# A change to a kernel

A Trainium2 kernel in raw Bass. Each change is traced through the code before it is run; then its result is given, and at the end why.

## The inputs

From the reference program:

~~~python
D_MODEL = 2048
BATCH = 1
SEQ = 256
DEPTH = 2
DEC_BATCH = 8
DEC_SEQ = 16
PAST_LEN = 128
CHUNK = 64
N_EVEN = (DEPTH + 1) // 2
N_ODD = DEPTH // 2
EPS = 1e-6
A_HEADS = 4
A_WIDTH = D_MODEL
A_HEAD_DIM = A_WIDTH // A_HEADS
GMLP_CHUNK = 128
B_HEADS = 8
B_DK = D_MODEL // B_HEADS
B_DV = D_MODEL // B_HEADS
B_WIDTH = B_HEADS * B_DV
ROPE_BASE = 10000.0
C_HEADS = 8
C_DK = D_MODEL // C_HEADS
C_DV = 2 * C_DK
C_WIDTH = C_HEADS * C_DV
GLA_RANK = 16
GLA_GATE_NORM = 16.0
GLA_BLOCK = 16
E_SPLITS = [A_WIDTH, A_WIDTH, A_WIDTH, B_HEADS * B_DK, B_HEADS * B_DK, B_WIDTH, B_WIDTH]
E_IN = sum(E_SPLITS)
E_MIX = A_WIDTH + B_WIDTH
O_SPLITS = [C_HEADS * C_DK, C_HEADS * C_DK, C_WIDTH, C_WIDTH, GLA_RANK]
O_IN = sum(O_SPLITS)
O_MIX = C_WIDTH
kernel_name = 'streaming_gmlp_retnet_gla_adaln'
_drawn_inputs = setup_inputs
def setup_inputs(seed: int = 0) -> dict:
    key = jax.random.key(seed)
    ks = jax.random.split(key, 24)
    f32 = jnp.float32
    nrm = lambda k, shape, s: jax.random.normal(k, shape, f32) * s
    return {
        'x_prompt': nrm(ks[0], (BATCH, SEQ, D_MODEL), 1.0),
        'x_sample': nrm(ks[1], (DEC_BATCH, DEC_SEQ, D_MODEL), 1.0),
        'state_ret': nrm(ks[2], (N_EVEN, DEC_BATCH, B_HEADS, B_DK, B_DV), B_DK ** -0.5),
        'state_gla': nrm(ks[3], (N_ODD, DEC_BATCH, C_HEADS, C_DK, C_DV), C_DK ** -0.5),
        'c_prompt': nrm(ks[4], (BATCH, D_MODEL), 1.0),
        'c_sample': nrm(ks[5], (DEC_BATCH, D_MODEL), 1.0),
        'norm_g': 1.0 + nrm(ks[6], (DEPTH, D_MODEL), 0.02),
        'w_mod': nrm(ks[7], (DEPTH, D_MODEL, 3 * D_MODEL), D_MODEL ** -0.5),
        'b_mod': nrm(ks[8], (DEPTH, 3 * D_MODEL), 0.02),
        'w_in_e': nrm(ks[9], (N_EVEN, D_MODEL, E_IN), D_MODEL ** -0.5),
        'gmlp_ln_g': 1.0 + nrm(ks[10], (N_EVEN, A_WIDTH), 0.02),
        'gmlp_ws': nrm(ks[11], (N_EVEN, A_HEADS, GMLP_CHUNK, GMLP_CHUNK), GMLP_CHUNK ** -0.5),
        'gmlp_bs': 1.0 + nrm(ks[12], (N_EVEN, A_HEADS, GMLP_CHUNK), 0.02),
        'ret_norm_g': 1.0 + nrm(ks[13], (N_EVEN, B_DV), 0.02),
        'w_out_e': nrm(ks[14], (N_EVEN, E_MIX, D_MODEL), E_MIX ** -0.5),
        'w_in_o': nrm(ks[15], (N_ODD, D_MODEL, O_IN), D_MODEL ** -0.5),
        'w_gk2': nrm(ks[16], (N_ODD, GLA_RANK, C_HEADS * C_DK), GLA_RANK ** -0.5),
        'b_gk': nrm(ks[17], (N_ODD, C_HEADS * C_DK), 0.02),
        'gla_norm_g': 1.0 + nrm(ks[18], (N_ODD, C_DV), 0.02),
        'w_out_o': nrm(ks[19], (N_ODD, O_MIX, D_MODEL), O_MIX ** -0.5),
        'final_g': 1.0 + nrm(ks[20], (D_MODEL,), 0.02),
    }
def setup_inputs(seed=0):
    import zlib
    import numpy as np
    out = dict(_drawn_inputs(seed))
    spreads = {}
    factors = {'gmlp_ln_g': 23.303,
     'gmlp_bs': 19.395,
     'ret_norm_g': 27.508,
     'b_gk': 4.852,
     'gla_norm_g': 100.645,
     'final_g': 23.025}
    for name, (base, spread) in spreads.items():
        noise = np.random.default_rng([zlib.crc32(name.encode()), seed]).standard_normal(out[name].shape)
        drawn = base * np.exp(spread * noise) if base else spread * noise
        out[name] = __import__('jax').numpy.asarray(drawn.astype(out[name].dtype))
    for name, factor in factors.items():
        out[name] = (out[name] * factor).astype(out[name].dtype)
    return out
~~~

## The kernel

This version passes the check below. Parts that the changes do not touch are left out, as marked.

~~~python
from contextlib import ExitStack
import numpy as np
import concourse.bass as bass
from concourse import mybir
from concourse.alu_op_type import AluOpType as ALU
F32 = mybir.dt.float32
F32R = mybir.dt.float32r
U8 = mybir.dt.uint8
ACT = mybir.ActivationFunctionType
P = 128
D = 2048
KT = D // P
NB = 8
LS = 16
NT = 3
NTOK = NT * P
SMP = 2 * P
W = 512
PAST = 128
A_HEADS, B_HEADS, C_HEADS = 4, 8, 8
# ... lines 21 to 28 left out
NSLOT = 4
GK = 2
LEAD = 16
# ... lines 32 to 37 left out
G_GATE = (0, 3)
GROUP = [(0, 8), (1, 0), (1, 4), (1, 8)]
# ... lines 40 to 66 left out
def build(nc, a, consts, outs):
# ... lines 68 to 76 left out
    with ExitStack() as ctx:
# ... lines 78 to 83 left out
        acc = bank("acc", [P, NT, W])
        T = [bank("turn0", [P, W]), bank("turn1", [P, W])]
        SC = bank("scores", [P, W])
        OB = [bank("mixed0", [P, W]), bank("mixed1", [P, W])]
        raw = [sb(f"raw{j}", [P, GK, W]) for j in range(NSLOT)]
        whi = [sb(f"whi{j}", [P, GK, W], F32R) for j in range(NSLOT)]
        wlo = [sb(f"wlo{j}", [P, GK, W], F32R) for j in range(NSLOT)]
        hT = [sb("hT_hi", [P, KT, NTOK], F32R), sb("hT_lo", [P, KT, NTOK], F32R)]
# ... lines 92 to 95 left out
        modT = sb("modT", [P, 2 * KT, NC9])
# ... lines 97 to 114 left out
        diag = carve(0, NT, P)
        modsb, gb = carve(7680, W), carve(8192, W)
        vrow, vecT = carve(5632, P), carve(10006, P)
        XB = [SC, OB[1]]
        PB = [SC, OB[1], T[0], T[1]]
# ... lines 120 to 122 left out
        hp, hs4 = carve(5776, 4, SMP), carve(6800, 4, P)
# ... lines 124 to 153 left out
        eb, bend = carve(256, KH, NB), carve(272, KH)
        qkTc = carve(276, 2 * KH, NTOK)
        onc = carve(276, NT, W)
        bb = carve(1812, KH, NTOK)
        ktok = carve(1812, NT, DK)
        qd, kd = carve(2580, KH, NTOK), carve(3348, KH, NTOK)
        lev = [carve(4116, KH, 2 * P), carve(4628, KH, 2 * P)]
        pstc = carve(4116, KH, DVC)
        ee = carve(5140, KH, NTOK)
# ... lines 163 to 165 left out
        flat = [t[:, :, :].rearrange("p a b -> p (a b)")[:, 0:KT * RANK].rearrange("p (k c) -> p k c", k=KT) for t in yT]
        wlr = flat
        fin_g = carve(2580, D)
        out_tmp = {"gm": carve(5120, NT, W), "rt": carve(3216, NT, W), "gl": carve(276, NT, W)}
        out_g = {"gm": carve(6656, 2, W), "rt": carve(5776, 2, W), "last rt": carve(4752, 2, W), "gl": carve(7444, 2, W)}
        edge_g = {"rt": carve(0, 2, W), "gl": carve(5140, 2, W)}
# ... lines 172 to 178 stand in the diff
            gl_const lrw_in lrw_hi lrw_done lrT_full ones_done lrT_hi lrT_done gkw_in gkw_hi gkw_done gk_full gk_ln
            gk_done rp_done op_done dif_done exp_done dec_done lev_used kt_full kt_done edge_in fg_in final_done y_out""".split()
        s = {n: sem(n) for n in names}
        raw_in = [sem(f"raw_in{j}") for j in range(NSLOT)]
        acc_out = [sem(f"acc_out{t}") for t in range(NT)]
# ... lines 184 to 187 left out
        def at_least(eng, sm, n):
            if not isinstance(n, int) or n > 0:
                eng.wait_ge(sm, n)
        def acc_ready(eng, t, ai, r, j=3):
            if t < 2:
                eng.wait_ge(s["acc_full"], 2 * ai + t + 1)
            else:
                eng.wait_ge(s["w_used"], 4 * r + (j + 1 + LEAD))
# ... lines 196 to 286 left out
        def _(sp):
# ... lines 288 to 316 left out
            def load_group(nb):
                i, k = group_of(nb)
                layer, p = GROUP[i]
# ... lines 320 to 368 left out
            def out(kind, pn, kb, r, ai, yi, oi, edge, before, behind=False):
                layer = int(kind == "gl")
                for j in range(NSLOT):
                    load(r, j, wo[layer][:, bass.ds(kb + GK * j, GK), bass.ds(pn * W, W)])
            def finish():
# ... lines 374 to 380 left out
                sp.wait_ge(s["va_out"], 16 * A_HEADS)
# ... lines 382 to 388 left out
        def _(pool):
            def start():
# ... lines 391 to 394 left out
                pool.drain()
# ... lines 396 to 407 left out
                for b in range(NB):
                    pool.dma_start(ws_diag[LS * b:LS * b + LS, :, LS * b:LS * b + LS],
                                   a["gmlp_ws"][0, :, 0:LS, 0:LS].rearrange("h t s -> t h s")).then_inc(s["ws_in"], 16)
                    pool.dma_start(bsT[LS * b:LS * b + LS, 1, :],
                                   a["gmlp_bs"][0, :, 0:LS].rearrange("h t -> t h")).then_inc(s["bs_in"], 16)
                pool.dma_start(bsT[:, 0, :], a["gmlp_bs"][0].rearrange("h t -> t h")).then_inc(s["bs_in"], 16)
                gate_bias(0)
            def rsqrt(n, t0=0, t1=NT):
                pool.wait_ge(s["ms_done"], n)
                pool.tensor_tensor(rstd[:, t0:t1], ms[:, t0:t1], neg_half[:, t0:t1], ALU.pow).then_inc(s["rstd_done"], 1)
            def low(layer, k):
                pool.wait_ge(s["hT_hi_done"], layer * KT + k + 1 + layer)
                pool.tensor_tensor(hT[1][:, k, :], hf[k % 2], hT[0][:, k, :].bitcast(F32),
                                   ALU.subtract).then_inc(s["hT_done"], 1)
            def modulation():
                rsqrt(1)
                for k in range(KT):
                    low(0, k)
            def gate_bias(n):
                layer, p = GROUP[G_GATE[n]]
                if n:
                    pool.wait_ge(s["gate_out"], 64 * n)
                for j in range(4):
                    pool.dma_start(gb[32 * j:32 * j + 32, :], b_m[layer, (p + j) * W:(p + j) * W + W].partition_broadcast(32))\
                        .then_inc(s["gb_in"], 16)
            def gate_store(n):
                layer, _ = GROUP[G_GATE[n]]
                pool.wait_ge(s["sel_done"], N_FIRST + G_GATE[n] + 1)
                for j in range(4):
                    pool.dma_start(gate_dram[layer, :, j * W:j * W + W], gb[32 * j:32 * j + NC9, :])\
# ... lines 438 to 440 left out
            def products(ai, y, gate_tile):
                for t in range(NT):
                    pool.wait_ge(acc_out[t], ai + LEAD)
                    pool.tensor_tensor(y[:, t, :], y[:, t, :], gate_tile(t), ALU.mult).then_inc(s["y_done"], 1)
# ... lines 445 to 458 left out
            def out(kind, pn, kb, r, ai, yi, oi, edge, before, behind=False):
                layer = int(kind == "gl")
# ... lines 461 to 468 left out
                pool.wait_ge(s["gate_out"], 64 * (layer + 1))
                pool.wait_ge(s["yb_full"], yi)
                pool.wait_ge(acc_out[2], ai + LEAD)
# ... lines 472 to 479 left out
                for t in range(NT):
                    pool.wait_ge(acc_out[t], ai + 1 + LEAD)
                    xs = x[:, t, bass.ds(pn * W, W)]
                    pool.tensor_tensor(xs, xs, out_tmp[kind][:, t, :], ALU.add).then_inc(s["x_added"], 1)
            def ret_setup():
                pool.wait_ge(s["x_added"], NT * O_RT + LEAD)
                pool.wait_ge(s["mix_done"], NT * A_HEADS + LEAD)
# ... lines 487 to 521 left out
            def ret(h, r, ai, oi, before, mid):
# ... lines 523 to 535 left out
                if isinstance(h, int) and h == B_HEADS - 1:
                    for g, c0, landed in ((out_g["last rt"], 0, s["g_in"]), (edge_g["rt"], 3 * W, s["edge_in"])):
                        pool.dma_start(g[:, 0, :], gate_dram[0, 0, c0:c0 + W].partition_broadcast(P)).then_inc(landed, 16)
                        pool.dma_start(g[:, 1, :], gate_dram[0, 1:NC9, c0:c0 + W]
                                       .rearrange("b (o n) -> b o n", o=1).to_broadcast([NB, LS, W])).then_inc(landed, 16)
# ... lines 541 to 549 left out
                pool.dma_start(gkw[0:RANK, :], a["w_gk2"][0, :, bass.ds(h * DK, DK)]).then_inc(s["gkw_in"], 16)
                pool.dma_start(gkw[RANK:RANK + 1, :], a["b_gk"][:, bass.ds(h * DK, DK)]).then_inc(s["gkw_in"], 16)
            def gla(h, r, ai, oi, before, mid, first):
                for c in range(NST):
                    st_load(gla_piece, st_g, h, c, 2)
                if first:
# ... lines 556 to 566 stand in the diff
                        low(1, k)
                    gate_weights(0)
                if mid:
                    mid()
                    ai = ai + 4
                pool.wait_ge(s["dec_done"], h * 5 + 1)
                apart(pool)
                spread_q(qd[:, :, SMP:NTOK])
# ... lines 575 to 602 left out
        def _(act):
            def split(r, j):
                jj, rr = (j + AHEAD) % NSLOT, r + (j + AHEAD) // NSLOT
                act.wait_ge(raw_in[jj], 32 * rr + (32 - 32 * R_RT))
                act.wait_ge(s["w_used"], 4 * r + j + LEAD)
                act.activation(whi[jj][:, :, :], raw[jj][:, :, :], ACT.Copy).then_inc(s["hi_ready"], 1)
# ... lines 609 to 611 left out
            def split_main(n):
# ... lines 613 to 616 left out
                if n >= NSLOT:
                    act.wait_ge(s["w_used"], n - NSLOT + 1 + LEAD)
                act.activation(whi[n % NSLOT][:, :, :], main_raw(n), ACT.Copy).then_inc(s["hi_ready"], 1)
            def start():
                act.wait_ge(s["cT_full"], 1)
                act.activation(cth, SC[:, 0:KT * NC9].rearrange("p (k c) -> p k c", k=KT), ACT.Tanh,
                               scale=0.5).then_inc(s["th_done"], 1)
                act.wait_ge(s["vec_full"], 1)
                act.activation(vecT, OB[0][:, 0:P], ACT.Copy).then_inc(s["vec_done"], 1)
            def panel_out(q):
                act.wait_ge(s["mod_used"], NBATCH * q + NBATCH)
                at_least(act, s["sel_full"], q)
                act.activation(modsb, T[q % 2][:, :], ACT.Copy).then_inc(s["modsb_done"], 1)
            def group_out(i):
                act.wait_ge(s["mod_used"], group_end(i))
                act.wait_ge(s["sel_full"], N_FIRST + i - 1)
                act.activation(modsb, T[0][:, :], ACT.Copy).then_inc(s["modsb_done"], 1)
            def prompt(layer, k):
                act.wait_ge(s["xT_full"], layer * KT + k + 1 + layer)
                if not layer:
                    at_least(act, s["hT_done"], k - 1)
                elif k >= 6:
                    act.wait_ge(s["hT_done"], KT + k)
                act.activation(hf[k % 2][:, 0:SMP], XB[k % 2][:, 0:SMP], ACT.Identity,
                               scale=modT[:, KT + k, 0:1], bias=modT[:, k, 0:1]).then_inc(s["h_prompt"], 1)
            def high(layer, k):
                act.wait_ge(s["h_done"], KT + k - 2 if layer else k + 1)
                act.activation(hT[0][:, k, :], hf[k % 2], ACT.Copy).then_inc(s["hT_hi_done"], 1)
            def modulation():
                panel_out(0)
                for m in range(2, 8):
                    k0 = 4 * (m // 2 - 1)
                    if m % 2 == 0:
# ... lines 650 to 654 left out
                        if m in (4, 6):
                            act.wait_ge(s["wsT_full"], m // 2 - 1)
                            act.activation(wsT_all[:, :, m // 2 - 2, :],
                                           OB[0][:, :].rearrange("p (h t) -> p h t", h=A_HEADS),
                                           ACT.Copy).then_inc(s["wsT_done"], 1)
# ... lines 660 to 768 left out
            def gla(h, r, ai, oi, before, mid, first):
                def gates():
# ... lines 771 to 773 left out
                    act.drain()
                    act.activation(ee, ee, ACT.Exp, scale=-1.0)
                    act.drain()
                    act.activation(ee, ee, ACT.Ln, bias=1.0).then_inc(s["gk_ln"], 1)
# ... lines 778 to 791 left out
                for t in range(NT):
                    acc_ready(act, t, ai, r + 1)
                    act.activation(vc[:, t, :], acc[:, t, :], ACT.Copy).then_inc(acc_out[t], 1)
                if first:
                    gates()
                def factors():
# ... lines 798 to 806 left out
                    act.drain()
# ... lines 808 to 810 left out
                    act.activation(eb, bb[:, :, SMP:NTOK].rearrange("p k (b l) -> p k b l", l=LS)[:, :, :, LS - 1],
                                   ACT.Exp, scale=GATE).then_inc(s["exp_done"], 1)
# ... lines 813 to 841 left out
                act.activation(koc, T[1][:, 0:DK], ACT.Copy, scale=parity[:, 1:2]).then_inc(s["kt_done"], 1)
                split(r + 3, 2)
                split(r + 3, 3)
                for t in range(NT):
                    acc_ready(act, t, ai + 1, r + 3)
                    act.activation(vc[:, t, :], acc[:, t, :], ACT.Copy).then_inc(acc_out[t], 1)
                split(r + 4, 0)
                act.wait_ge(s["o_full"], h * 2 + (2 * B_HEADS + 1))
                for t in range(2):
                    act.activation(onc[:, t, :], OB[t][:, :], ACT.Copy).then_inc(s["op_done"], 1)
                for kt in range(KH):
                    act.wait_ge(s["pst_full"], h * KH + (B_HEADS + kt + 1))
                    act.activation(pstc[:, kt, :], T[kt][:, :], ACT.Copy).then_inc(s["pst_done"], 1)
# ... lines 855 to 857 left out
                for t in range(NT):
# ... lines 859 to 861 left out
                    act.activation(wc[t], acc[:, t, :], ACT.Tanh, scale=0.5).then_inc(s["z_tanh"], 1)
            def gate_high(h):
                act.wait_ge(s["gkw_in"], h * 32 + 32)
                for p in (0, 32):
                    last = act.activation(gk3[p:p + RANK + 1, :], gkw[0:RANK + 1, :], ACT.Copy)
                last.then_inc(s["gkw_hi"], 1)
            def first_tiles(r):
# ... lines 869 to 886 stand in the diff
                    high(1, 2 * g)
                    high(1, 2 * g + 1)
                    split(r + (g - 1) // NSLOT, (g - 1) % NSLOT)
                split(r + 1, 3)
                act.wait_ge(s["lrT_full"], 1)
                act.wait_ge(s["ones_done"], 1)
                for p in (0, 64):
                    last = act.activation(lr3[p:p + RANK, :], OB[0][0:RANK, 0:NTOK], ACT.Copy)
# ... lines 895 to 897 left out
            def level_exp(n):
                w = 64 << n
                v = lev[n % 2].rearrange("p k (n w) -> p k n w", w=w)
                for kt in range(KH):
                    act.activation(v[:, kt, :, 0:w // 2], v[:, kt, :, 0:w // 2], ACT.Exp, scale=-GATE)
                    last = act.activation(v[:, kt, :, w // 2:w], v[:, kt, :, w // 2:w], ACT.Exp, scale=GATE)
# ... lines 904 to 907 left out
        def _(dve):
            def split(r, j):
                jj, rr = (j + AHEAD) % NSLOT, r + (j + AHEAD) // NSLOT
                dve.wait_ge(s["hi_ready"], 4 * rr + (jj + 1))
                dve.tensor_tensor(wlo[jj][:, :, :], raw[jj][:, :, :], whi[jj][:, :, :].bitcast(F32),
                                  ALU.subtract).then_inc(s["lo_ready"], 1)
# ... lines 914 to 916 left out
            def split_main(n):
                j = n % NSLOT
                dve.wait_ge(s["hi_ready"], n + 1)
                dve.tensor_tensor(wlo[j][:, :, :], main_raw(n), whi[j][:, :, :].bitcast(F32),
                                  ALU.subtract).then_inc(s["lo_ready"], 1)
            def start():
# ... lines 923 to 928 left out
                dve.drain()
                dve.tensor_scalar(cT[:, :, 0:NC9], cTf, 0.5, None, ALU.mult).then_inc(s["cT_done"], 1)
# ... lines 931 to 934 left out
            def norm(pieces, src, n, scale=None, between=None):
                aggregate(pieces, src)
                dve.tensor_tensor(sq, mean_var[:, :, 0], mean_var[:, :, 0], ALU.mult)
                dve.drain()
                dve.tensor_tensor(ms, sq, mean_var[:, :, 1], ALU.add)
                dve.drain()
                if scale is not None:
                    dve.tensor_tensor(ms, ms, scale, ALU.mult)
                    dve.drain()
                dve.tensor_scalar(ms, ms, EPS, None, ALU.add).then_inc(s["ms_done"], 1)
# ... lines 945 to 947 left out
            def aggregate(pieces, src):
# ... lines 949 to 952 left out
                dve.drain()
                for t in range(NT):
                    dve.bn_aggr(small[:, 2 * t:2 * t + 2], stats[:, t, 0:pieces, :])
                dve.drain()
            def tile_norm(t0, t1, n, between=None):
                dve.drain()
                for t in range(t0, t1):
                    dve.bn_aggr(small[:, 2 * t:2 * t + 2], stats[:, t, 0:4, :])
                dve.drain()
                dve.tensor_tensor(sq[:, t0:t1], mean_var[:, t0:t1, 0], mean_var[:, t0:t1, 0], ALU.mult)
                dve.drain()
                dve.tensor_tensor(ms[:, t0:t1], sq[:, t0:t1], mean_var[:, t0:t1, 1], ALU.add)
                dve.drain()
                dve.tensor_scalar(ms[:, t0:t1], ms[:, t0:t1], EPS, None, ALU.add).then_inc(s["ms_done"], 1)
                if between:
                    between()
                dve.wait_ge(s["rstd_done"], n)
            def diagonals(t0=0, t1=NT):
                for t in range(t0, t1):
                    last = dve.tensor_scalar(diag[:, t, :], ident[:, :], rstd[:, t:t + 1], None, ALU.mult)
                last.then_inc(s["diag_done"], 1)
            def per_stream(k):
                return modT[:, k, 1:NC9].rearrange("p (b o) -> p b o", o=1).to_broadcast([P, NB, LS])
            def four(k):
                return modT[:, k:k + 4, 1:NC9].rearrange("p k (b o) -> p k b o", o=1).to_broadcast([P, 4, NB, LS])
            def sample(layer, k):
                dve.wait_ge(s["h_prompt"], layer * KT + k + 1)
# ... lines 980 to 982 left out
                dve.drain()
                dve.tensor_tensor(hs, hs, per_stream(k), ALU.add).then_inc(s["h_done"], 1)
            def vec(c):
                return vecT[:, c:c + 4].rearrange("p (c o) -> p c o", o=1).to_broadcast([P, 4, NC9])
            def selected(q, src):
# ... lines 988 to 990 left out
                last = dve.tensor_tensor(m, src[:, 0:4 * NC9].rearrange("p (c n) -> p c n", c=4),
                                         vec(4 * p), ALU.add)
                if p >= 4:
                    dve.drain()
                    last = dve.scalar_tensor_tensor(out=m, in0=m, scalar=1.0, in1=vec(96 + 4 * (p - 4)),
# ... lines 996 to 999 left out
            def group_turned(i):
                layer, p = GROUP[i]
# ... lines 1002 to 1004 left out
                last = dve.tensor_tensor(m, src, group_vec(48 * layer + 4 * p), ALU.add)
                if p:
                    dve.drain()
                    last = dve.scalar_tensor_tensor(out=m, in0=m, scalar=1.0, in1=group_vec(96 + KT * layer),
# ... lines 1009 to 1038 left out
            def turned(before, q0, wide=False):
                kind, h, yi, yb = before
                for q in (q0, q0 + 1):
                    src = turn_bank(kind, q, wide)[:, 0:NTOK].rearrange("p (o n) -> p o n", o=1)
                    dve.wait_ge(s["yb_hi"], yi + (q + 1))
                    dve.scalar_tensor_tensor(out=yT[1][:, bass.ds(yb + q, 1), :],
                                             in0=src, scalar=0.5,
                                             in1=yT[0][:, bass.ds(yb + q, 1), :].bitcast(F32),
                                             op0=ALU.mult, op1=ALU.subtract).then_inc(s["yb_lo"], 1)
            def silu(z0, th, z, t0=0, t1=NT):
                for t in range(t0, t1):
                    dve.wait_ge(s["z_tanh"], z0 + (t + 1))
                    dve.scalar_tensor_tensor(out=th(t), in0=th(t), scalar=1.0, in1=z(t),
                                             op0=ALU.add, op1=ALU.mult).then_inc(acc_out[t], 1)
            def gmlp(h, n0, ai, before):
                dve.wait_ge(s["wsT_done"], 2)
                dve.drain()
# ... lines 1056 to 1059 left out
                def norm_stats():
                    for t in range(NT):
                        dve.wait_ge(acc_out[t], ai + 1 + LEAD)
                    aggregate(1, lambda t, q: va[:, t, :])
                    dve.tensor_scalar(ms, mean_var[:, :, 1], EPS, None, ALU.add).then_inc(s["ms_done"], 1)
                def normalise():
# ... lines 1066 to 1069 left out
                    dve.drain()
                def weigh():
                    dve.wait_ge(s["ln_in"], h * 16 + 16)
                    for t in range(NT):
                        dve.tensor_tensor(va[:, t, :], va[:, t, :], ln_g, ALU.mult).then_inc(s["va_done"], 1)
                def mixed():
                    for t in range(NT):
                        dve.wait_ge(s["mix_full"], h * NT + (t + 1) + LEAD)
                        dve.wait_ge(acc_out[t], ai + 2 + LEAD)
                        dve.scalar_tensor_tensor(out=ug[:, t, :], in0=(OB[0], OB[1], SC)[t][:, :],
                                                 scalar=bs_cur[:, t // 2:t // 2 + 1], in1=ug[:, t, :],
                                                 op0=ALU.add, op1=ALU.mult).then_inc(s["mix_done"], 1)
# ... lines 1082 to 1109 left out
            def edge_tile(kind, t, ai, oi, r):
# ... lines 1111 to 1115 left out
                dve.tensor_tensor(tmp, acc[:, t, :], edge_g[kind][:, t // 2, :], ALU.mult)\
                   .then_inc(acc_out[t], 1)
                dve.drain()
                dve.tensor_tensor(xs, xs, tmp, ALU.add).then_inc(s["x_added"], 1)
                dve.drain()
                dve.bn_stats(stats[:, t, 3, :], xs)
            def panel_done(kind, ai, oi, r, j, g_kind=None):
                dve.wait_ge(s["g_in"], oi * 32 + (0 if kind == "gl" else 32))
                for t in range(NT):
                    acc_ready(dve, t, ai, r, j)
                    at_least(dve, s["x_added"], oi * NT + (t - 2) + LEAD)
                    dve.tensor_tensor(out_tmp[kind][:, t, :], acc[:, t, :], out_g[g_kind or kind][:, t // 2, :], ALU.mult)\
                       .then_inc(acc_out[t], 1)
            def out(kind, pn, kb, r, ai, yi, oi, edge, before, behind=False):
                split(r, 0)
                if not behind and kind != "gm" and not (isinstance(pn, int) and pn == 0):
                    dve.drain()
# ... lines 1133 to 1137 left out
                if edge:
                    for t in range(2):
                        edge_tile(kind, t, ai, oi, r)
                        if kind == "gl":
                            tile_norm(t, t + 1, 3 + A_HEADS + B_HEADS + C_HEADS + t + 1)
                            dve.wait_ge(s["fg_in"], 16)
# ... lines 1144 to 1156 stand in the diff
                        ret_norm(before)
                        dve.drain()
                        for t in range(NT):
                            dve.tensor_tensor(onb[:, t, :], onb[:, t, :], wb[:, t, :], ALU.mult).then_inc(s["y_done"], 1)
                        ret_update(before, 0)
# ... lines 1162 to 1173 left out
            def ret_update(before, c):
                for i in range(2):
                    dve.wait_ge(s["up_full"], before[1] * (2 * CH_RT) + (2 * c + i + 1))
                    half = state[c][:, W * i:W * i + W]
                    dve.scalar_tensor_tensor(out=half, in0=half, scalar=hc[:, HC_S:HC_S + 1], in1=ret_up_bank(c, i)[:, :],
                                             op0=ALU.mult, op1=ALU.add).then_inc(s["up_done"], 1)
            def ret_norm(before):
# ... lines 1181 to 1187 left out
                dve.drain()
                for t in range(NT):
                    dve.scalar_tensor_tensor(out=onb[:, t, :], in0=o_tile(t), scalar=fac[:, t:t + 1], in1=ret_g,
                                             op0=ALU.mult, op1=ALU.mult).then_inc(s["o_done"], 1)
# ... lines 1192 to 1195 left out
            def ret(h, r, ai, oi, before, mid):
# ... lines 1197 to 1214 left out
                dve.drain()
                dve.tensor_copy(hc, hc_all[:, bass.ds(h, 1), :].rearrange("p o c -> p (o c)"))
                for t in range(NT):
                    dve.drain()
                    dve.wait_ge(acc_out[t], ai + 1 + LEAD)
# ... lines 1220 to 1224 left out
                    dve.drain()
                    v4 = qkr[:, t, :].rearrange("p (q n) -> p q n", q=4)
                    dve.tensor_tensor(v4, v4, cs[:, t:t + 1, :].to_broadcast([P, 4, P]), ALU.mult)
                    dve.drain()
                    o = qkr[:, t, :].rearrange("p (q e n) -> p q e n", q=2, e=2)
                    dve.tensor_tensor(o[:, :, 0, :], o[:, :, 0, :], sv[:, :, 0, :], ALU.subtract)
                    dve.tensor_tensor(o[:, :, 1, :], o[:, :, 1, :], sv[:, :, 1, :], ALU.add).then_inc(s["rot_done"], 1)
# ... lines 1232 to 1243 left out
                dve.tensor_scalar(kob, k2, hc[:, HC_KO:HC_KO + 1], None, ALU.mult)
                for t in range(2):
                    kt_ = qkr[:, t, DK:2 * DK]
                    dve.tensor_scalar(kt_, kt_, hc[:, HC_K + t:HC_K + t + 1], None, ALU.mult)
                dve.drain()
                dve.tensor_scalar(k2, k2, hc[:, HC_KE:HC_KE + 1], None, ALU.mult).then_inc(s["kd_done"], 1)
                splits(r + 3)
                dve.wait_ge(s["sc_full"], h + 1)
                for n, (c0, c1) in enumerate(((0, 256), (256, 384), (384, 512))):
                    last = dve.scalar_tensor_tensor(out=sTb[:, c0:c1], in0=SC[:, c0:c1],
                                                    scalar=hc[:, HC_PW + n:HC_PW + n + 1], in1=mask01[:, c0:c1],
                                                    op0=ALU.mult, op1=ALU.mult)
                last.then_inc(s["sT_done"], 1)
                silu(h * NT + Z_RT, lambda t: wb[:, t, :], lambda t: acc[:, t, DVB:W])
            def first_tiles(r):
# ... lines 1259 to 1272 stand in the diff
                        split(r + (k - 3) // 2 // NSLOT, (k - 3) // 2 % NSLOT)
                split(r + 1, 3)
                dve.memset(sTc, 0.0)
                dve.wait_ge(s["lrT_hi"], 1)
                dve.tensor_tensor(lr3[32:32 + RANK, :], OB[0][0:RANK, 0:NTOK], lr3[0:RANK, :].bitcast(F32),
# ... lines 1278 to 1285 left out
            def level_diff(n):
                w = 64 << n
                v = lev[n % 2].rearrange("p k (n w) -> p k n w", w=w)
                b = bb[:, :, 0:SMP].rearrange("p k (n w) -> p k n w", w=w)
                for kt in range(KH):
                    last = dve.tensor_tensor(v[:, kt], b[:, kt],
# ... lines 1292 to 1294 left out
            def level_mult(n):
# ... lines 1296 to 1299 left out
                for kt in range(KH):
                    dve.tensor_tensor(v[:, kt, :, 0:w // 2], v[:, kt, :, 0:w // 2], k[:, kt, :, 0:w // 2], ALU.mult)
                    last = dve.tensor_tensor(v[:, kt, :, w // 2:w], v[:, kt, :, w // 2:w], q[:, kt, :, w // 2:w],
                                             ALU.mult)
                last.then_inc(s["dec_done"], 1)
            def gla(h, r, ai, oi, before, mid, first):
# ... lines 1306 to 1321 left out
                dve.drain()
                for kt in range(KH):
                    dve.tensor_tensor_scan(bb[:, kt, :], smask, ee[:, kt, :], 0.0, ALU.mult, ALU.add)
                dve.drain()
# ... lines 1326 to 1333 left out
                for kt in range(KH):
                    dve.tensor_tensor(e16[:, kt], b16[:, kt], b16[:, kt, :, LS - 1:LS].to_broadcast([P, NB, LS]),
                                      ALU.subtract)
                    last = dve.tensor_tensor(e32[:, kt], b32[:, kt], b32[:, kt, :, 15:16].to_broadcast([P, 8, 32]),
# ... lines 1338 to 1349 left out
                dve.tensor_tensor(kd, kd, qkTc[:, KH:2 * KH, :], ALU.mult).then_inc(s["dec_done"], 1)
                level_mult(0)
                level_mult(1)
                dve.tensor_tensor(ee, ee, qkTc[:, KH:2 * KH, :], ALU.mult).then_inc(s["dec_done"], 1)
# ... lines 1354 to 1405 left out
            def final(t, c):
                part = x[:, t, D // 2 * c:D // 2 * c + D // 2]
                dve.scalar_tensor_tensor(out=part, in0=part, scalar=rstd[:, t:t + 1],
                                         in1=fin_g[:, D // 2 * c:D // 2 * c + D // 2],
                                         op0=ALU.mult, op1=ALU.mult).then_inc(s["final_done"], 1)
# ... lines 1411 to 1417 left out
        def _(pe):
            def mm(out, lhsT, rhs, start=True, stop=True):
                return pe.matmul(out, lhsT, rhs, start=start, stop=stop, skip_group_check=True)
            def granule(n, j, lhs, k0, first, last, ai):
                pe.wait_ge(s["lo_ready"], n + 1)
                for t in range(NT):
                    if first:
                        at_least(pe, acc_out[t], ai + LEAD)
                    for k in range(GK):
                        a_hi, a_lo = (part[:, k0 + k, P * t:P * t + P] for part in lhs)
# ... lines 1428 to 1432 left out
                ins.then_inc(s["w_used"], 1)
            def by_tile(r, ai, lhs, n, ts, first, last):
                for t in ts:
                    if first:
                        at_least(pe, acc_out[t], ai + LEAD)
                    for g in n:
                        if t == ts[0]:
                            pe.wait_ge(s["lo_ready"], 4 * r + g + 1)
                        for k in range(GK):
                            a_hi, a_lo = (part[:, GK * g + k, P * t:P * t + P] for part in lhs)
                            start = first and g == 0 and k == 0
                            mm(acc[:, t, :], a_hi, whi[g][:, k, :], start, False)
                            mm(acc[:, t, :], a_hi, wlo[g][:, k, :], False, False)
                            ins = mm(acc[:, t, :], a_lo, whi[g][:, k, :], False, last and g == n[-1] and k == GK - 1)
                        if t == 2:
                            ins.then_inc(s["w_used"], 1)
                    if last and t < 2:
                        ins.then_inc(s["acc_full"], 1)
# ... lines 1451 to 1472 left out
            def group_batch(nb):
# ... lines 1474 to 1480 left out
                for j in range(4):
                    ins = mm(T[0][32 * j:32 * j + CROW, :], cT[:, k, :], MT[SLOT[nb]][j // 2][:, j % 2, :],
                             k == 0, k == KT - 1)
                ins.then_inc(s["mod_used"], 1)
            def turn_group(i):
                pe.wait_ge(s["modsb_done"], N_FIRST + i)
                pe.wait_ge(s["sel_done"], N_FIRST + i)
                for c in range(4):
                    ins = pe.transpose(T[1][:, P * c:P * c + P], modsb[:, P * c:P * c + P], ident[:, :])
                ins.then_inc(s["sel_full"], 1)
            def select(q, dst):
                pe.wait_ge(s["modsb_done"], q + 1)
                at_least(pe, s["sel_done"], q)
                for c in range(4):
                    ins = mm(dst[:, NC9 * c:NC9 * c + NC9], modsb[:, P * c:P * c + P], sel[:, :])
                ins.then_inc(s["sel_full"], 1)
            def turn_x(layer, k):
                pe.wait_ge(s["diag_done"], 2 * layer + 1)
# ... lines 1499 to 1505 stand in the diff
                ins.then_inc(s["xT_full"], 1)
            def va_main(g):
                pe.wait_ge(s["hT_done"], GK * g + GK)
                granule(g, g % NSLOT, hT, GK * g, g == 0, g == 7, A_GM)
            def modulation():
                pe.wait_ge(s["cT_done"], 1)
                pe.wait_ge(s["vec_done"], 1)
                for m in range(8):
                    k0 = 4 * (m // 2 - 1)
                    for b in range(NBATCH):
                        if b == 0:
                            at_least(pe, s["modsb_done"], m - 1)
# ... lines 1518 to 1568 left out
            def gmlp(h, n0, ai, before):
                def mix():
                    pe.wait_ge(s["va_done"], h * NT + NT + LEAD)
                    pe.wait_ge(s["wcur_done"], h + 1)
                    for t in range(NT):
                        mm((OB[0], OB[1], SC)[t][:, :], wsT[:, t // 2, :], va[:, t, :]).then_inc(s["mix_full"], 1)
# ... lines 1575 to 1633 left out
            def ret_prompt(before):
# ... lines 1635 to 1640 left out
                mm(OB[0][:, DVB:W], sTb[:, 2 * P:3 * P], vb[:, 1, :], False, True).then_inc(s["o_full"], 1)
# ... lines 1642 to 1674 left out
            def ret(h, r, ai, oi, before, mid):
# ... lines 1676 to 1699 left out
                def scores():
                    if before and not mid:
                        turned(before)
                    pe.wait_ge(s["qkT_done"], h * NT + NT)
                    at_least(pe, s["sT_done"], h + LEAD)
                    for k0, q0, n, c0 in ((0, 0, 256, 0), (128, 128, 128, 256), (256, 256, 128, 384)):
                        for kt in range(KH):
                            ins = mm(SC[:, c0:c0 + n], qkT[:, KH + kt, k0:k0 + P], qkT[:, kt, q0:q0 + n],
# ... lines 1708 to 1713 stand in the diff
                for k in range(4):
                    for t in range(2):
                        ins = mm(PB[k][:, P * t:P * t + P], x[:, t, P * k:P * k + P], diag[:, t, :])
                    ins.then_inc(s["xT_full"], 1)
                def low_rank(g):
                    for k in (2 * g, 2 * g + 1):
                        for n, (hp_, wp) in enumerate(((0, 0), (0, 1), (1, 0))):
                            ins = mm(OB[0][0:RANK, 0:NTOK], wlr[wp][:, k, :], hT[hp_][:, k, :],
                                     k == 0 and n == 0, k == KT - 1 and n == 2)
# ... lines 1723 to 1741 stand in the diff
                    if g < 7:
                        turn_x(1, 2 * g + 2)
                        turn_x(1, 2 * g + 3)
                    pe.wait_ge(s["hT_done"], KT + 2 * g + 3)
                    low_rank(g)
                    granule(4 * r + g, g % NSLOT, hT, GK * g, False, g == 7, ai)
                pe.wait_ge(s["lrT_done"], 1)
            def gla(h, r, ai, oi, before, mid, first):
                def gates():
                    pe.wait_ge(s["gkw_done"], h + 1)
                    pe.wait_ge(s["up_done"], h * (2 * CH_GL) + 2 * N_RT)
                    for kt in range(KH):
                        mm(OB[kt][:, 0:NTOK], gk3[0:65 + RANK, P * kt:P * kt + P], lr3[0:65 + RANK, :])\
# ... lines 1755 to 1763 left out
                def turn(t):
                    pe.wait_ge(acc_out[t], ai + 1 + LEAD)
# ... lines 1766 to 1816 left out
                def prompt():
                    for t in range(NT):
                        pe.wait_ge(acc_out[t], ai + 2 + LEAD)
# ... lines 1820 to 1823 left out
                    mm(OB[1][:, :], sTc[:, 2 * P:3 * P], vc[:, 1, :], False, True).then_inc(s["o_full"], 1)
# ... lines 1825 to 1922 left out
~~~

## The check

Each version is built for the chip and then run in the instruction-level simulator with its race detector on. The run must end, and the outputs must be finite and agree with the reference within bounds. A version can fail by a data race, a semaphore race, a deadlock, NaN or inf, wrong values, a read of memory that it has not written, or a refusal by the build. The simulator fills memory that was never written with NaN and refuses most reads of bytes that still belong to an earlier tile.

## Change 1, to the kernel above

~~~diff
--- before.py
+++ after.py
@@ -172,7 +172,7 @@
         names = """passed hi_ready lo_ready w_used acc_full const_in ws_in bs_in x_in c_in ident_done
             cT_full th_done cT_done zero_done ws_zero ws_masked wsT_full wsT_done
             vrow_in vec_full vec_done gb_in gate_out mod_used modsb_done sel_full sel_done ms_done rstd_done diag_done
-            xT_full h_prompt h_done hT_hi_done hT_done
+            xT_full h_prompt hs_high h_done hT_hi_done hT_done
             ln_in wcur_done va_done va_out mix_full mix_done z_tanh y_done yb_full yb_hi yb_lo g_in x_added
             rt_const rot_done qkT_full qkT_done sc_full sT_done kd_done qm_done v_done o_full o_done
             pst_full pst_done pst_out up_full up_done
@@ -556,11 +556,12 @@
                     rsqrt(2 + A_HEADS + B_HEADS, 0, 2)
                     for k in range(4):
                         pool.wait_ge(s["hT_hi_done"], KT + k + 1)
+                        pool.wait_ge(s["h_prompt"], KT + k + 1)
                         pool.tensor_tensor(hT[1][:, k, 0:SMP], hp[:, k, :], hT[0][:, k, 0:SMP].bitcast(F32),
                                            ALU.subtract).then_inc(s["hT_done"], 1)
                         if k == 1:
                             rsqrt(3 + A_HEADS + B_HEADS, 2, 3)
-                    pool.wait_ge(s["hT_hi_done"], KT + 5)
+                    pool.wait_ge(s["h_done"], KT + 1)
                     pool.tensor_tensor(hT[1][:, 0:4, SMP:NTOK], hs4, hT[0][:, 0:4, SMP:NTOK].bitcast(F32),
                                        ALU.subtract).then_inc(s["hT_done"], 1)
                     for k in range(4, KT):
@@ -869,18 +870,14 @@
                 act.wait_ge(s["sel_done"], N_SEL)
                 for k in range(4):
                     act.wait_ge(s["xT_full"], KT + k + 1)
+                    act.activation(hT[0][:, k, 0:SMP], PB[k][:, 0:SMP], ACT.Identity,
+                                   scale=modT[:, KT + k, 0:1], bias=modT[:, k, 0:1]).then_inc(s["hT_hi_done"], 1)
                     act.activation(hp[:, k, :], PB[k][:, 0:SMP], ACT.Identity,
                                    scale=modT[:, KT + k, 0:1], bias=modT[:, k, 0:1]).then_inc(s["h_prompt"], 1)
-                    if k % 2:
-                        act.drain()
-                        for i in (k - 1, k):
-                            act.activation(hT[0][:, i, 0:SMP], hp[:, i, :], ACT.Copy).then_inc(s["hT_hi_done"], 1)
                 split(r, 0)
                 act.wait_ge(s["x_added"], NT * O_GL + LEAD)
                 act.wait_ge(s["lrw_in"], 16)
                 act.activation(wlr[0], wlr_raw, ACT.Copy).then_inc(s["lrw_hi"], 1)
-                act.wait_ge(s["h_done"], KT + 1)
-                act.activation(hT[0][:, 0:4, SMP:NTOK], hs4, ACT.Copy).then_inc(s["hT_hi_done"], 1)
                 for g in range(2, KT // 2):
                     prompt(1, 2 * g)
                     prompt(1, 2 * g + 1)
@@ -1144,13 +1141,15 @@
                             for c in range(2 - t):
                                 final(t, c)
                     if kind == "rt":
-                        tile_norm(0, 2, 2 + A_HEADS + B_HEADS, lambda: split(r, 1))
+                        tile_norm(0, 2, 2 + A_HEADS + B_HEADS)
                         diagonals(0, 2)
+                        split(r, 1)
                         split(r, 2)
                     edge_tile(kind, 2, ai, oi, r)
                     if kind == "rt":
-                        tile_norm(2, 3, 3 + A_HEADS + B_HEADS, lambda: split(r, 3))
+                        tile_norm(2, 3, 3 + A_HEADS + B_HEADS)
                         diagonals(2, 3)
+                        split(r, 3)
                     return
                 if True:
                     if kind == "rt" and before:
@@ -1259,14 +1258,16 @@
                 for p in (0, 32, 64):
                     last = dve.tensor_copy(lr3[p:p + 32, :], ident[p:p + 32, (RANK, 0, 64 + RANK)[p // 32]:(RANK, 0, 64 + RANK)[p // 32] + 1].to_broadcast([32, NTOK]))
                 last.then_inc(s["ones_done"], 1)
+                dve.wait_ge(s["xT_full"], KT + 5)
+                v = hs4.rearrange("p k (b l) -> p k b l", b=NB)
+                dve.tensor_tensor(v, T[0][:, :].rearrange("p (k b l) -> p k b l", k=4, b=NB), four(KT), ALU.mult)
+                dve.drain()
+                dve.tensor_tensor(hT[0][:, 0:4, SMP:NTOK].rearrange("p k (b l) -> p k b l", b=NB), v, four(0), ALU.add)\
+                   .then_inc(s["hs_high"], 1)
+                dve.tensor_tensor(v, v, four(0), ALU.add).then_inc(s["h_done"], 1)
                 dve.wait_ge(s["lrw_hi"], 1)
                 dve.tensor_tensor(wlr[1], wlr_raw, wlr[0].bitcast(F32), ALU.subtract).then_inc(s["lrw_done"], 1)
                 split(r, 0)
-                dve.wait_ge(s["xT_full"], KT + 5)
-                v = hs4.rearrange("p k (b l) -> p k b l", b=NB)
-                dve.tensor_tensor(v, XB[0][:, :].rearrange("p (k b l) -> p k b l", k=4, b=NB), four(KT), ALU.mult)
-                dve.drain()
-                dve.tensor_tensor(v, v, four(0), ALU.add).then_inc(s["h_done"], 1)
                 for k in range(4, KT):
                     sample(1, k)
                     if k % 2:
@@ -1499,7 +1500,8 @@
                 if not layer:
                     at_least(pe, s["h_done"], k - 1)
                 else:
-                    pe.wait_ge(s["h_done"], KT + max(k - 4, 1))
+                    if k > 5:
+                        pe.wait_ge(s["h_done"], KT + k - 4)
                     pe.wait_ge(s["h_prompt"], KT + max(k - 1, 4))
                 for t in range(NT):
                     ins = mm(XB[k % 2][:, P * t:P * t + P], x[:, t, P * k:P * k + P], diag[:, t, :])
@@ -1708,6 +1710,25 @@
                                      kt == 0, kt == KH - 1)
                     ins.then_inc(s["sc_full"], 1)
                 project(r + 2, ai + 1, {1: first_turns, 5: scores})
+            def high_first(r, ai, n, ts, high_in, low_in):
+                ks = [k for g in n for k in range(GK * g, GK * g + GK)]
+                for t in ts:
+                    if n[0] == 0:
+                        at_least(pe, acc_out[t], ai + LEAD)
+                    for k in ks:
+                        if t == ts[0]:
+                            pe.wait_ge(s["lo_ready"], 4 * r + k // GK + 1)
+                            high_in(k)
+                        a_hi = hT[0][:, k, P * t:P * t + P]
+                        mm(acc[:, t, :], a_hi, whi[k // GK][:, k % GK, :], k == 0, False)
+                        mm(acc[:, t, :], a_hi, wlo[k // GK][:, k % GK, :], False, False)
+                for t in ts:
+                    for k in ks:
+                        if t == ts[0]:
+                            low_in(k)
+                        ins = mm(acc[:, t, :], hT[1][:, k, P * t:P * t + P], whi[k // GK][:, k % GK, :], False, False)
+                        if t == 2 and k % GK == GK - 1:
+                            ins.then_inc(s["w_used"], 1)
             def first_projection(r, ai):
                 pe.wait_ge(s["o_done"], NT * B_HEADS + LEAD)
                 pe.wait_ge(s["diag_done"], 2)
@@ -1723,19 +1744,18 @@
                     if g == 7:
                         ins.then_inc(s["lrT_full"], 1)
                 for g in range(2):
-                    pe.wait_ge(s["hT_done"], KT + 2 * g + 2)
-                    by_tile(r, ai, hT, (g,), (0, 1), g == 0, False)
-                    if g == 0:
-                        pe.wait_ge(s["h_prompt"], KT + 4)
-                        pe.wait_ge(s["diag_done"], 3)
-                        for k in range(4):
-                            ins = mm(XB[0][:, P * k:P * k + P], x[:, 2, P * k:P * k + P], diag[:, 2, :])
-                        ins.then_inc(s["xT_full"], 1)
+                    high_first(r, ai, (g,), (0, 1), lambda k: pe.wait_ge(s["hT_hi_done"], KT + k + 1),
+                               lambda k: pe.wait_ge(s["hT_done"], KT + k + 1))
+                pe.wait_ge(s["h_prompt"], KT + 3)
+                pe.wait_ge(s["diag_done"], 3)
+                for k in range(4):
+                    ins = mm(T[0][:, P * k:P * k + P], x[:, 2, P * k:P * k + P], diag[:, 2, :])
+                ins.then_inc(s["xT_full"], 1)
                 turn_x(1, 4)
                 turn_x(1, 5)
+                high_first(r, ai, (0, 1), (2,), lambda k: pe.wait_ge(s["hs_high"], 1),
+                           lambda k: pe.wait_ge(s["hT_done"], KT + 5))
                 pe.wait_ge(s["lrw_done"], 1)
-                pe.wait_ge(s["hT_done"], KT + 5)
-                by_tile(r, ai, hT, (0, 1), (2,), True, False)
                 low_rank(0)
                 low_rank(1)
                 for g in range(2, 8):
~~~

### Trace

1. The diff, in order.
 - Names: a new semaphore `hs_high`.
 - Pool `gla(first)`: the first four prompt lows also wait on `h_prompt` KT+k+1. The sample low waits on `h_done` KT+1 instead of `hT_hi_done` KT+5.
 - ACT `first_tiles`: `hT[0][:, k, 0:SMP]` is written straight from `PB[k]` and `hp` afterwards. The drain, the copies, the `h_done` wait and the sample copy that incremented `hT_hi_done` are gone.
 - DVE `out`: the splits move from inside `tile_norm` to after `diagonals`.
 - DVE `first_tiles`: the sample block moves earlier, reads `T[0]`, writes `hT[0][:, 0:4, SMP:NTOK]` with `hs_high`, then `hs4` with `h_done`.
 - PE `turn_x`: the `h_done` wait applies only for k > 5.
 - PE: a new `high_first`.
 - PE `first_projection`: uses `high_first`, puts tile 2's turns in `T[0]`, and reorders.

2. ACT, first four tiles. `PB` is SC, OB[1], T[0], T[1]. PE writes them under `xT_full` KT+1..KT+4, and ACT waits `xT_full` KT+k+1 before reading. ACT then writes `hT[0]` (increment `hT_hi_done`) and `hp` (increment `h_prompt`), both from PSUM, a legal source for ScalarE. Does Pool read `hp` too early? Its new wait `h_prompt` KT+k+1 closes that.

3. Tile 2's turns in `T[0]`. PE waits `h_prompt` KT+3 before writing it. Reader k=2 is the third increment, on `PB[2]` = T[0], so that use is finished. DVE waits `xT_full` KT+5, the increment on the last of the four matmuls. Closed.

4. `turn_x(1, 4)` writes XB[0] = SC and waits `h_prompt` KT+max(3, 4) = KT+4. Reader k=0 of SC is done. `turn_x(1, 5)` writes OB[1] under the same wait, and reader k=1 is done. The sample block no longer uses SC, so dropping the `h_done` wait for k = 4 and 5 exposes nothing there. For k = 6 the wait is `h_done` KT+2, which is `sample(1, 4)` after the block's one increment. Closed.

5. DVE sample block. `v` is written, then `dve.drain()`, then `hT[0]` from `v + four(0)` with `hs_high`, then `v` in place with `h_done`. Pool waits for `h_done` KT+1 before reading both `hs4` and `hT[0]`. The `hT[0]` write precedes the `h_done` instruction on VectorE, whose queue is strict FIFO by the Trainium skill's PSUM page. The tile 2 high products on PE wait `hs_high` 1. Each read has a producer.

6. `high_first`. For g=0 and ts (0, 1): `lo_ready` 4r+1, `hT_hi_done` KT+1 and KT+2, high products, then `hT_done` KT+1 and KT+2. For g=1: KT+3 and KT+4. `start` is k == 0, so each acc tile clears its bank once. For ts (2,), `w_used` is incremented at k = 1 and 3, twice, the same number as two granules in the old `by_tile`. `low_in` waits `hT_done` KT+5, four prompt lows and one sample low. Counts agree.

7. DVE `out`: does moving the splits block the rsqrt? `tile_norm(0, 2, ...)` increments `ms_done` and waits `rstd_done`. Pool issues `rsqrt(..., 0, 2)` first in its block, and no split is needed for it. `rsqrt(..., 2, 3)` follows k == 1, which needs `hT_hi_done` KT+2, reached through PE after `diag_done` 2. No cycle is visible among these lines.

8. Now the total of `hT_hi_done`, whose increment list lost an entry. Before the change, layer 1 gave 4 (prompt copies) + 1 (sample copy) + 12 (`high(1, 4..15)`) = 17 on top of layer 0's 16. Layer 0's 16 fits the old wait KT+5 after exactly five increments. The unchanged helper is
 `pool.wait_ge(s["hT_hi_done"], layer * KT + k + 1 + layer)`.
 For layer 1 that asks for KT+k+2: at k=4, KT+6 = 22. Before, this meant 4 + 1 + `high(1, 4)`, an exact match. Now the sample increment goes to `hs_high`, so `high(1, 4)` brings the count to KT+5 = 21 and `high(1, 5)` to 22. Each `low(1, k)` therefore waits for `high(1, k+1)`.

9. Does that extra step close a cycle in the loop? At g=2, ACT issues `prompt(1, 4)` and `prompt(1, 5)`, where k < 6 means no `hT_done` wait, then `high(1, 4)` and `high(1, 5)`. `high(1, 5)` waits `h_done` KT+3, given by the batch and samples 4 and 5. Count 22: `low(1, 4)` runs and `hT_done` becomes KT+6.
 At g=3, `prompt(1, 6)` waits `hT_done` KT+6 and passes. `prompt(1, 7)` executes `act.wait_ge(s["hT_done"], KT + k)` = KT+7. That is four prompt lows, one sample low, `low(1, 4)` and `low(1, 5)`. `low(1, 5)` waits `hT_hi_done` KT+7 = 23, meaning `high(1, 6)`. ACT issues `high(1, 6)` only after `prompt(1, 7)`. ACT waits on Pool and Pool waits on ACT.

10. Could another increment supply 23? The diff shows the whole of ACT's loop head and the printed part shows its remainder: two `high` calls and a split per trip. DVE and Pool add nothing to `hT_hi_done` in the printed lines, and an unseen extra increment would already have shifted the old exact counts in step 8. Even without the `prompt` wait, `low(1, 15)` asks for KT+17 = 33 while the total reaches 32. The PE loop also waits on `hT_done` at g=3: `pe.wait_ge(s["hT_done"], KT + 2 * g + 3)` = KT+9, never reached.

11. Weighing. The new accesses of steps 2 to 6 between engines are ordered by printed waits, and the moved splits show no cycle. The fault met is the count of `hT_hi_done`, left one short by the removed sample copy while `low(1, k)` still adds `layer`. It holds on every schedule and stops ACT at `prompt(1, 7)`, Pool at `low(1, 5)`, then PE and DVE behind them. The forecast is a deadlock in the first tiles of the second layer.

Verdict before the run: it deadlocks (chance of passing: 3 in 100).

### Result

The version deadlocked.

~~~text
DeadlockException: Deadlock detected!
simulate(): machine quiescent with 55 timeline(s) still parked — deadlock:
  core 0 I-1426: parked on SemWait { wait: SyncWait { sync_type: semaphore, id: 102, ant_name: Some("lo_ready"), wait_mode: sem_ge_imm, wait_value: Some(294), wait_reg: None }, receive_overhead_ns: 0 }
  core 0 I-16543: parked on SemWait { wait: SyncWait { sync_type: semaphore, id: 136, ant_name: Some("hT_done"), wait_mode: sem_ge_imm, wait_value: Some(23), wait_reg: None }, receive_overhead_ns: 29 }
~~~

## Trying a fix

Steps 8 and 9 found this fault. The parked `hT_done` 23 is KT+7, which `low(1, 5)` must supply; ACT's `prompt(1, 7)` and PE at g=2 both ask for it. `lo_ready` 294 likely follows. `low` must stop counting the removed sample increment.

~~~diff
--- before.py
+++ after.py
@@ -417,5 +417,5 @@
                 pool.tensor_tensor(rstd[:, t0:t1], ms[:, t0:t1], neg_half[:, t0:t1], ALU.pow).then_inc(s["rstd_done"], 1)
             def low(layer, k):
-                pool.wait_ge(s["hT_hi_done"], layer * KT + k + 1 + layer)
+                pool.wait_ge(s["hT_hi_done"], layer * KT + k + 1)
                 pool.tensor_tensor(hT[1][:, k, :], hf[k % 2], hT[0][:, k, :].bitcast(F32),
                                    ALU.subtract).then_inc(s["hT_done"], 1)
~~~

With four prompt increments and one per `high(1, k)`, KT+k+1 is exactly the count that `high(1, k)` leaves, and `low(1, 15)` asks for 32 of 32. Layer 0 keeps its value. The waits on `h_done`, `xT_full` and `hT_done` still count their extra sample entries, which remain. The main risk is a race in the new `T[0]` or `hs4` uses, or a left-out wait on the old count; the printed lines show neither. Chance of passing: 88 in 100.

The patched version passed the check.

The run confirms the cause: with only the wait in `low` changed, the deadlock is gone and the check passes; the patched version was not run on a chip. The patch cures the fault, adds no order and gives up no part of the change. Layer 0 keeps its count, and the printed lines show no other wait to mend. The wait for `lo_ready` 294 is met too once the wait in `low` is mended, so it followed from this fault; which line holds that wait the message does not tell.

## Why change 1 failed

The rule, which comes from the code's own counts: a wait may ask for no more increments than can arrive before it without its own result. Before the change, the second `+ layer` stood for ACT's copy of `hs4`, issued after the four prompt copies and before `high(1, 4)`, so each `low(1, k)` followed `high(1, k)`. A chip would hang as well, since these are real semaphore waits that cannot be met (not run).

The trace in hindsight. Steps 8 and 9 decided it: the lost increment, then the cycle between `prompt(1, 7)` and `low(1, 5)`. Step 10 is false in "The PE loop also waits on `hT_done` at g=3": PE stops at g = 2, where `KT + 2 * g + 3` is 23, so it never gets to the wait for 25. Its totals, 33 asked and 32 given, are right. The runs settle its doubt over an unseen increment of `hT_hi_done`. Step 5 took the order of two DVE writes from a queue being strict FIFO, which is issue order; the patched version keeps those writes, so the check accepts them, and nothing is settled about a chip.

To carry over. When a change moves a semaphore's increment to another semaphore or engine, recount every remaining wait on the old one, including waits in unchanged helpers whose constants include that increment.
